# A change to a kernel

A Trainium2 kernel in raw Bass. Each change is traced through the code before it is run; then its result is given, and at the end why.

## The inputs

From the reference program:

~~~python
D_MODEL = 1024
BATCH = 1
SEQ = 512
DEPTH = 2
POOL_GROUPS = 4
POOL_GROUP_DIM = 64
POOL_WINDOWS = (2, 4, 8, 16)
D_POOL = POOL_GROUPS * POOL_GROUP_DIM
D_CONV = 256
CONV_WIDTH = 31
N_HEADS = 8
N_KV_HEADS = 2
HEAD_DIM = 64
D_ATTN = N_HEADS * HEAD_DIM
D_KV = N_KV_HEADS * HEAD_DIM
IDX_HEADS = 8
IDX_DIM = 64
TOPK_MAX = 256
Q_BLOCK = 128
ROPE_THETA = 10000.0
N_BRANCH = 3
IN_SIZES = (D_POOL, 2 * D_CONV, D_ATTN, D_KV, D_KV, IDX_HEADS * IDX_DIM, IDX_DIM, IDX_HEADS, N_BRANCH * D_MODEL)
D_IN = sum(IN_SIZES)
D_FF = 2816
FFN_CONV_WIDTH = 3
LN_EPS = 1e-5
DEEPNORM_ALPHA = (2 * DEPTH) ** 0.25
DEEPNORM_BETA = (8 * DEPTH) ** -0.25
GRID_W = 64
CTX_LEN = 256
N_EVEN = (DEPTH + 1) // 2
N_ODD = DEPTH // 2
EPS = 1e-6
RWKV_HEAD = 64
RWKV_HEADS = (3 * D_MODEL // 4) // RWKV_HEAD
RWKV_W = RWKV_HEADS * RWKV_HEAD
LORA_W = 64
LORA_A = 64
FOUR_GROUPS = 4
FOUR_W = D_MODEL - RWKV_W
FOUR_GROUP_W = FOUR_W // FOUR_GROUPS
MIX_W = RWKV_W + FOUR_W
RWKV_GN_EPS = 64e-5
def setup_inputs(seed=0):
    out = dict(first_inputs(seed))
    for name, value in second_inputs(seed + 1).items():
        if name != "x":
            out[name + "_2"] = value
    return out
def setup_inputs(seed=0):
    import zlib
    import numpy as np
    out = dict(_drawn_inputs(seed))
    spreads = {}
    factors = {'b_in': 4.073,
     'conv_dw_b': 5.036,
     'conv_ln_g': 8.0,
     'conv_ln_b': 8.0,
     'ffn_dw_b': 4.527,
     'ev_w2_2': 5.599,
     'ev_lnx_b_2': 4.477}
    for name, (base, spread) in spreads.items():
        noise = np.random.default_rng([zlib.crc32(name.encode()), seed]).standard_normal(out[name].shape)
        drawn = base * np.exp(spread * noise) if base else spread * noise
        out[name] = __import__('jax').numpy.asarray(drawn.astype(out[name].dtype))
    for name, factor in factors.items():
        out[name] = (out[name] * factor).astype(out[name].dtype)
    return out
~~~

## The kernel

This version passes the check below. Parts that the changes do not touch are left out, as marked.

~~~python
import math
from contextlib import ExitStack, contextmanager
import numpy as np
import concourse.bass as bass
from concourse import mybir
F32 = mybir.dt.float32
F32R = mybir.dt.float32r
I32 = mybir.dt.int32
ALU = mybir.AluOpType
ACT = mybir.ActivationFunctionType
AX_X = mybir.AxisListType.X
P = 128
# ... lines 13 to 34 left out
CH = 64
NCH = T2 // CH
# ... lines 37 to 48 left out
def const_table():
# ... lines 50 to 62 left out
    same = (p[:, None] // 64 == p[None, :] // 64).astype(float)
# ... lines 64 to 90 left out
    for b in (1, 2, 4, 8, 16, 32):
        off = (s // (2 * b) == q // (2 * b)) * (s // b != q // b)
# ... lines 93 to 103 left out
    widths, at = {}, 0
# ... lines 105 to 124 left out
CONSTS, CONST_AT = const_table()
class Used:
    sems, held, turn = [], None, 0
# ... lines 128 to 131 left out
def stage(nc, names, ahead=None):
    ctx = ExitStack()
    Used.turn = 1 - Used.turn
# ... lines 135 to 138 left out
    sems += [ctx.enter_context(nc.semaphore(f"{n}_{Used.turn}")) for n in names.split()]
# ... lines 140 to 157 left out
        self.engine, self.sem, self.count = engine, sem, 0
# ... lines 159 to 162 left out
def cols(ap, at, n=1):
# ... lines 164 to 170 left out
    for view, row, at in vectors:
# ... lines 172 to 181 left out
        last = nc.tensor.matmul(out[32 * j:32 * j + 32, :], mean_w[:, 0:32], x[:, n * j:n * j + n], start=start, stop=stop)
# ... lines 183 to 186 left out
        last = nc.tensor.matmul(banks[:, j, 0:strips.shape[1]], pick[ps, :], strips[ps, :], start=True, stop=True)
# ... lines 188 to 192 left out
class Deviation:
    NAMES = "dev_summed dev_safe dev_root dev_inverted dev_spread "
    COUNT = 5
    def __init__(self, nc, sems, psum, bank, first_bank, pick, strips, eps):
# ... lines 197 to 215 left out
def norm_stats(nc, x, sq, room, psum, common, eps, ahead):
    K, T = x.shape[1], x.shape[2]
# ... lines 218 to 272 left out
        V = self.nc.vector
# ... lines 274 to 290 left out
class Ring:
    def __init__(self, nc, ctx, name, landing, width, split=2):
        sb = lambda what, n, dt: ctx.enter_context(nc.sbuf_tensor(f"{name}_{what}", [P, n, width], dt))
# ... lines 294 to 300 left out
class Ahead:
    turn = 0
    def __init__(self, nc, ring, loads, split=0):
        Ahead.turn = (Ahead.turn + 1) % 3
        self.nc, self.ring, self.loads, self.split = nc, ring, loads, split
        self.held = ExitStack()
        self.sems = [self.held.enter_context(nc.semaphore(f"ahead{Ahead.turn}_landed{i}")) for i in range(ring.landing)]
# ... lines 308 to 320 left out
    def __init__(self, nc, sems, ring, loads, groups, psum, regions, raw_tiles=(), both=(), ahead=None, pieces=1, need=None):
# ... lines 322 to 326 left out
        self.psum, self.regions, self.need = psum, regions, need
# ... lines 328 to 346 left out
        at, width = self.regions[self.region_at[g] % len(self.regions)]
# ... lines 348 to 426 left out
        last = self.issue(pe, g, products, 0, raw, hi, lo, by_piece)
# ... lines 428 to 438 left out
        last = self.issue(pe, g, products[a:b], a, None, self.ring.hi[i], self.ring.lo[i], False)
# ... lines 440 to 449 left out
def block_of(at, k, n, left=0, width=None):
# ... lines 451 to 456 left out
class Modulation:
    NAMES = "rows_ready rows_taken mod_turned mod_taken "
    COUNT = 4
    def __init__(self, nc, sems, landed, w, tiles, places, silu, made_rows, mod, psum, row_bank, turned_bank, fold):
        self.nc, self.w, self.tiles, self.places, self.silu, self.made_rows, self.fold = nc, w, tiles, places, silu, made_rows, fold
        self.landed, self.mod = landed, mod
        self.ready, self.taken, self.turned, self.stored = sems
# ... lines 464 to 485 left out
    def take_rows(self, act, i):
        act.wait_ge(self.ready, i + 1)
        if i:
            act.wait_ge(self.turned, i)
        self.nc.scalar.activation(self.made_rows, self.rows, ACT.Identity).then_inc(self.taken, 1)
    def turn(self, pe, i):
        pe.wait_ge(self.taken, i + 1)
        if i:
            pe.wait_ge(self.stored, i)
        for c in range(MOD_TILE // P):
            last = self.nc.tensor.matmul(self.columns[:, 2 * c:2 * c + 2], self.made_rows[:, c * P:(c + 1) * P], self.fold, start=True, stop=True)
        last.then_inc(self.turned, 1)
    def store(self, dve, i):
        dve.wait_ge(self.turned, i + 1)
# ... lines 500 to 612 left out
    V, S = nc.vector, nc.scalar
# ... lines 614 to 753 left out
def attention(nc, l, q, kd, qi, ki, v, wi, o, psum, common, ring, loads, groups, evacuate, ahead):
    ident = common["ident"]
    with ExitStack() as ctx:
        sb = lambda name, shape: ctx.enter_context(nc.sbuf_tensor(f"{name}{l}", shape, F32))
# ... lines 758 to 773 left out
        with stage(nc, Products.names(ring, ahead) + names, ahead) as (block, sems):
# ... lines 775 to 777 left out
            bank = lambda b, n=512: psum[:, b * 512:b * 512 + n]
            score_bank = lambda n, width: bank(n % 2, width)
            logit_bank = lambda n, width: bank(2 + n % 2, width)
            half_of = lambda h: slice(64 * (h % 2), 64 * (h % 2) + 64)
# ... lines 782 to 788 left out
            def _(pe):
# ... lines 790 to 802 left out
                def turn(b, h):
                    n = b * HEADS + h
                    pe.wait_ge(normed, n + 1)
                    if n >= 1:
                        pe.wait_ge(turned_taken, n)
                    for s_ in range(b + 1):
                        last = nc.tensor.transpose(bank(6)[:, s_ * P:(s_ + 1) * P], prob[:, h, s_ * P:(s_ + 1) * P], ident)
                    last.then_inc(turned, 1)
                def values(b, n):
# ... lines 812 to 815 left out
                    for s_ in range(b + 1):
                        for e in range(2):
                            last = nc.tensor.matmul(bank(7, 2 * P)[64 * e:64 * e + 64, :], v[:, s_, 64 * n:64 * n + 64],
# ... lines 819 to 825 left out
                for b, h in places:
# ... lines 827 to 832 left out
                    if h >= 3:
                        turn(b, h - 3)
# ... lines 835 to 837 left out
            def _(act):
# ... lines 839 to 858 left out
                def take(b, h):
                    n = b * HEADS + h
                    act.wait_ge(turned, n + 1)
                    if b and h % 4 == 0:
                        act.wait_ge(pv_ready, 2 * (b - 1) + h // 4 + 1)
                    nc.scalar.activation(prob_t[:, h // 4, 0:b + 1, h % 4, :],
                                         bank(6, (b + 1) * P).rearrange("p (s n) -> p s n", n=P), ACT.Identity)\
# ... lines 866 to 879 left out
            def _(dve):
# ... lines 881 to 900 left out
                def peak(b, h):
                    n, S = b * HEADS + h, (b + 1) * P
                    dve.wait_ge(scores_ready, n + 1)
                    if b:
                        dve.wait_ge(turned, n - HEADS + 1)
# ... lines 906 to 916 left out
                def take_values(b, n):
                    done = 2 * b + n
                    dve.wait_ge(pv_ready, done + 1)
                    nc.vector.tensor_copy(o[:, 2 * n:2 * n + 2, b * P:(b + 1) * P],
                                          bank(7, 2 * P).rearrange("p (c n) -> p c n", c=2)).then_inc(o_taken, 1)
# ... lines 922 to 938 left out
def dense(nc, offset, n_k, moving, step=256, columns=None, start=True, stop=True):
    def product(k, i, which, part):
        def issue(raw, hi, lo, region):
            at = offset + k * step
            to = region[:, columns[0]:columns[1]] if columns else region
            return nc.tensor.matmul(to, (hi, lo)[which][:, at:at + P], moving(k)[part],
# ... lines 945 to 950 left out
    vectors, at, row = [], {}, 0
# ... lines 952 to 958 left out
        at[name] = row
# ... lines 960 to 967 left out
def begin(nc, w, table, common, psum, h, norm_columns, mod, places, dram, ahead):
    V, S, PE = nc.vector, nc.scalar, nc.tensor
    ident, mean_d = common["ident"], common["mean_d"]
    vectors, at = second_vectors(w)
# ... lines 972 to 974 left out
    with ExitStack() as ctx:
        sb = lambda name, shape, dt=F32: ctx.enter_context(nc.sbuf_tensor("start_" + name, shape, dt))
# ... lines 977 to 990 left out
        with stage(nc, names + Deviation.NAMES + Modulation.landing(tiles) + Modulation.NAMES) as (block, sems):
# ... lines 992 to 998 left out
            def transfer(engine, start):
                engine.wait_ge(rows_zeroed, 1)
                for view, tile, r, to in pieces[start::2]:
                    k, width = view.shape
                    engine.dma_start(rows[r:r + k, tile, to:to + width], view).then_inc(rows_landed, 16)
# ... lines 1004 to 1031 left out
            def _(pe):
# ... lines 1033 to 1062 left out
                part.turn(pe, 0)
                pe.wait_ge(centered, KD)
                dev.pe(pe)
                for i in range(1, tiles):
                    part.make(pe, i)
                    part.turn(pe, i)
# ... lines 1069 to 1099 left out
            def _(dve):
                chain = Chain(dve, step)
                def take_chunk(i, to):
                    dve.wait_ge(chunk_turned, i + 1)
                    V.tensor_copy(to, chunk_bank(i, to.shape[1])).then_inc(chunk_taken, 1)
# ... lines 1105 to 1151 left out
def first_block_layer(nc, ctx, l, w, h, gates, rstd, parts, common, psum, rope_dram, columns, last_norm, mod, mod_tiles, silu_dram, ring,
# ... lines 1153 to 1155 left out
    vectors, at = [], {}
# ... lines 1157 to 1159 left out
        at[name] = row
# ... lines 1161 to 1182 left out
    with ctx:
        sb = lambda name, shape: ctx.enter_context(nc.sbuf_tensor(f"{name}{l}", shape, F32))
# ... lines 1185 to 1194 left out
        with ExitStack() as inner:
# ... lines 1196 to 1225 left out
            turns_of = lambda g: [n for n, turn in enumerate(turns) if turn[0] == g]
            done_at = {w_: g for g, w_ in enumerate(what)}
            keys_copied, index_copied = done_at["qi", 1], done_at["qi", 3]
            def evacuate(g, region):
                kind, i = what[g]
                if kind in home:
                    to = home[kind](i)
                    rows_ = slice(0, to.shape[0])
                    return nc.scalar.activation(to, region[rows_, :], ACT.Identity, bias=col("b_" + kind, i)[rows_, :])
# ... lines 1235 to 1242 left out
            names = (Products.names(ring, tiles) + "rows_zeroed rows_landed rope_landed columns_turned columns_ready turned turn_taken "
                     "copies_landed step " + NormEnd.NAMES)
            with stage(nc, names, tiles) as (block, sems):
                s = Products(nc, sems, ring, loads, groups, psum, [(512 * b, 512) for b in ((0, 5, 1, 2, 3, 4) if l else range(6))], ahead=tiles)
                s.first = s.made + 1
                rows_zeroed, rows_landed, rope_landed, columns_turned, columns_ready, turned, turn_taken, copies_landed, step = s.more[:9]
                norm = NormEnd(nc, s.more[9:], h, rstd, *last_norm, parts)
                @block.sync
                def _(sp):
                    sp.wait_ge(rows_zeroed, 1)
                    for view, tile, r, to in pieces:
                        k, width = view.shape
                        sp.dma_start(rows[r:r + k, tile, to:to + width], view).then_inc(rows_landed, 16)
# ... lines 1256 to 1262 left out
                def _(pe):
                    first_two(pe, s, KD, 3, lambda c: norm.wait(pe, c))
                    for g in range(len(groups)):
# ... lines 1266 to 1272 left out
                        for n in turns_of(g - 1):
# ... lines 1274 to 1285 left out
                            last.then_inc(turned, 1)
# ... lines 1287 to 1310 left out
                def _(dve):
# ... lines 1312 to 1319 left out
                    def turn(n):
                        _, kind, x = turns[n]
                        k, made = x.shape[0], rotated[n % 2]
                        dve.wait_ge(turned, n + 1)
                        if kind == "wi":
                            nc.vector.tensor_copy(wi[:, :, :], made[:, 0:QB * HEADS].rearrange("p (b n) -> p b n", b=QB)).then_inc(turn_taken, 1)
                        elif kind == "v":
                            nc.vector.tensor_copy(v[:, :, :], made.rearrange("p (b n) -> p b n", b=QB)).then_inc(turn_taken, 1)
                        else:
                            chain.then(nc.vector.tensor_tensor(rope_t[0:k, n % 2, :], made[0:k, :], sin[0:k, :], ALU.mult))
                            chain.then(nc.vector.tensor_tensor(x, x, cos[0:k, :], ALU.mult))
                            nc.vector.tensor_tensor(x, x, rope_t[0:k, n % 2, :], ALU.add).then_inc(turn_taken, 1)
# ... lines 1332 to 1347 left out
                    for n in range(len(turns)):
                        turn(n)
# ... lines 1350 to 1354 left out
                    for i in range(2):
                        dve.wait_ge(s.by_act, s.evacuated(done_at[("pool", i)], "act"))
                        a, b = sums[:, 0, :], sums[:, 1, :]
                        for half in range(2):
                            ps = slice(64 * half, 64 * half + 64)
# ... lines 1360 to 1431 left out
LEVELS = (2, 4, 8, 16, 32)
def wide(psum, i):
    return psum[:, i * 1024 + 1024 - T2:(i + 1) * 1024]
def even_sums(nc, last_norm, mod, coef, room, sq, kept, kept_dram, h, xc, xc_dram, mus, stats, strips, at, psum, common, ahead):
    V, S = nc.vector, nc.scalar
# ... lines 1437 to 1443 left out
    with stage(nc, names) as (block, sems):
# ... lines 1445 to 1447 left out
        after = Deviation(nc, sems[17:], psum, 0, 4, common["strips"], next_roots, EPS2)
# ... lines 1449 to 1498 left out
        def _(dve):
# ... lines 1500 to 1523 left out
            V.tensor_tensor(chunks, chunks, row("ada_b", 3 * KD * DEPTH).unsqueeze(2).to_broadcast([P, 3 * KD * DEPTH, 2]), ALU.add).then_inc(biased, 1)
            dve.wait_ge(biased, 1)
            for l in range(DEPTH):
                pre, post = (row(name, KD * DEPTH)[:, KD * l:KD * (l + 1)].unsqueeze(1).to_broadcast([P, 2, KD]) for name in ("pre", "post"))
# ... lines 1528 to 1532 left out
def even_products(nc, w, u_dram, gates_dram, hn, gated, lora, w2, masks, parts, ring, loads, tables, raw, stats, mus, h, xc,
                  psum, common, coef, k_k, inv_norms, ahead):
    V, S, PE = nc.vector, nc.scalar, nc.tensor
# ... lines 1536 to 1538 left out
    spans = ((0, slice(CTX, T2), h), (1, slice(0, CTX), xc))
# ... lines 1540 to 1697 left out
def even_layer(nc, w, h, last_norm, mod, xc, xc_dram, kept, kept_dram, common, psum, columns, at, coef):
# ... lines 1699 to 1701 left out
    with ExitStack() as ctx:
        sb = lambda name, *shape: ctx.enter_context(nc.sbuf_tensor("second_" + name, [P, *shape], F32))
# ... lines 1704 to 1721 left out
def halves_matmul(nc, out, lhsT, rhs, start=True, stop=True, crossed=False):
    for hf in range(2):
        ps, to = slice(64 * hf, 64 * hf + 64), 1 - hf if crossed else hf
        last = nc.tensor.matmul(out[64 * to:64 * to + 64, :], lhsT[ps, :], rhs[ps, :], start=start, stop=stop)
    return last
def group_starts(d):
    order = chunk_order(d)
    return [min(order[4 * g:4 * g + 4]) for g in range(GROUPS)]
class Steps:
    NAMES = "p_ready p_taken u_ready u_taken s_ready state_ready state_scaled y_summed s_begun out_ready o_added "
    COUNT = 11
    PER_CHUNK = 4
    def __init__(self, nc, sems, i, buf, psum):
        self.nc, self.i, self.buf = nc, i, buf
        (self.p_ready, self.p_taken, self.u_ready, self.u_taken, self.s_ready, self.state_ready, self.state_scaled,
         self.y_summed, self.s_begun, self.out_ready, self.o_added) = sems
        self.order, self.starts = chunk_order(i % 2), group_starts(i % 2)
        self.p, self.u = (psum[:, 6 * 512 + CH * x:6 * 512 + CH * (x + 1)] for x in range(2))
        self.y, self.s = psum[:, 7 * 512:7 * 512 + 4 * CH], psum[:, 7 * 512 + 4 * CH:7 * 512 + 5 * CH]
        self.p_sb, self.u_sb, self.scaled = buf.put[:, 0, :], buf.put[:, 1, :], buf.put[:, 2, :]
    def v(self, k):
        return self.buf.v_tok[:, self.i // 2 % 2, self.order[k], :]
    def y_of(self, k):
        c = self.order[k] - self.starts[k // 4]
# ... lines 1746 to 1752 stand in the diff
    def begin_y(self, k):
        b, nc, n = self.buf, self.nc, self.order[k]
        last = halves_matmul(nc, self.y_of(k), self.u_sb, b.mats[:, slot_of(self.i, n), CH:2 * CH], start=True, stop=False)
        if k:
            last = halves_matmul(nc, self.y_of(k), b.st[:, k % 2, :], b.ar[:, self.i % 3, n, CH:], start=False, stop=False)
        last.then_inc(self.y_summed, 1)
    def end_y(self, pe, k):
        pe.wait_ge(self.y_summed, k + 1)
        last = halves_matmul(self.nc, self.y_of(k), self.v(k), self.buf.ntrk[:, slot_of(self.i, self.order[k]), CH:],
                             start=False, stop=True, crossed=True)
        if k % 4 == 3:
            last.then_inc(self.out_ready, 1)
    def pe(self, pe, what, k):
        b, nc = self.buf, self.nc
        n, g = self.order[k], k // 4
        slot = slot_of(self.i, n)
# ... lines 1769 to 1775 stand in the diff
        elif what == "u":
# ... lines 1777 to 1783 stand in the diff
            if k % 4 == 0 and g:
                pe.wait_ge(self.o_added, g)
                self.begin_s(k)
            pe.wait_ge(self.u_taken, k + 1)
            if k + 1 < NCH:
                self.begin_p(k + 1)
                pe.wait_ge(self.s_begun, k + 1)
                halves_matmul(nc, self.s, b.mats[:, slot, 2 * CH:3 * CH], self.u_sb, start=False, stop=True).then_inc(self.s_ready, 1)
# ... lines 1792 to 1794 left out
    def act(self, act, what, k):
        b, S = self.buf, self.nc.scalar
        if what == "p":
            if k:
                n = self.order[k]
                act.wait_ge(self.state_ready, k)
                S.activation(self.scaled, b.st[:, k % 2, :], ACT.Identity, scale=b.decay[:, self.i % 3, n:n + 1]).then_inc(self.state_scaled, 1)
            act.wait_ge(self.p_ready, k + 1)
            S.activation(self.p_sb, self.p, ACT.Identity).then_inc(self.p_taken, 1)
        elif what == "u":
            act.wait_ge(self.u_ready, k + 1)
            S.activation(self.u_sb, self.u, ACT.Identity).then_inc(self.u_taken, 1)
    def dve(self, dve, what, k):
        b, V = self.buf, self.nc.vector
        if what == "s" and k + 1 < NCH:
            decay = b.decay[:, self.i % 3, self.order[k]:self.order[k] + 1]
            dve.wait_ge(self.s_ready, k + 1)
            if k:
                dve.wait_ge(self.state_scaled, k)
                V.scalar_tensor_tensor(b.st[:, (k + 1) % 2, :], self.s, decay, self.scaled, ALU.mult, ALU.add).then_inc(self.state_ready, 1)
            else:
                V.tensor_scalar(b.st[:, 1, :], self.s, decay, None, ALU.mult).then_inc(self.state_ready, 1)
# ... lines 1817 to 1821 left out
    def due(self, slot, slots):
        turns = self.PER_CHUNK * NCH if self.i >= 0 else 0
        here = range(turns * slot // slots, turns * (slot + 1) // slots)
        return [("pus"[t % self.PER_CHUNK], t // self.PER_CHUNK) for t in here if t % self.PER_CHUNK < 3]
class Operands:
    def __init__(self, sb):
        self.ntrk, self.wb = sb("ntrk", SLOTS, 2 * CH), sb("wb", SLOTS, 2 * CH)
        self.mats = sb("mats", SLOTS, 4 * CH)
        self.ar, self.bk = sb("ar", 3, NCH, 2 * CH), sb("bk", 2, NCH, 2 * CH)
        self.v_tok = sb("v_tok", 2, NCH, CH)
        self.put, self.st = sb("put", 3, CH), sb("st", 2, CH)
# ... lines 1833 to 1840 left out
def rwkv(nc, w, u_dram, o_dram, common, psum, col, at, columns, masks, w2, lora, inv_norms):
    passes = 2 * RW_PAIRS
    with ExitStack() as ctx:
        sb = lambda name, *shape: ctx.enter_context(nc.sbuf_tensor("second_" + name, [P, *shape], F32))
        m0 = CONST_AT["upper"][0]
        mask = lambda name: masks[:, CONST_AT[name][0] - m0:sum(CONST_AT[name]) - m0]
# ... lines 1847 to 1850 left out
        buf = Operands(sb)
        y, off = sb("y", NCH, CH), sb("off", 2, 4, CH)
        omka = sb("omka", RW_PAIRS)
        NORM_LOADS = 16 * (4 + 4 - SPLIT[1][0] // (T2 // 4) + 1)
        V, S, PE, G = nc.vector, nc.scalar, nc.tensor, nc.gpsimd
# ... lines 1856 to 1858 left out
        eye = mask("eye64")
# ... lines 1860 to 1863 left out
        class Terms:
# ... lines 1865 to 1868 left out
            def __init__(self, sems, i, stores=None):
# ... lines 1870 to 1878 left out
                ar, bk = buf.ar[:, i % 3, :, :], buf.bk[:, i % 2, :, :]
                self.a_op, self.r_op, self.b_op, self.k_op = ar[:, :, 0:CH], ar[:, :, CH:], bk[:, :, 0:CH], bk[:, :, CH:]
                self.decay = buf.decay[:, i % 3, :]
                self.n_sums = 1 if self.d == 0 else 2
            def load(self, sp):
                if self.loads:
                    sp.dma_start(rkv[:, :, :], triple(self.p)).then_inc(self.rkv_landed, 16)
                if self.stores is not None:
                    sp.dma_start(o_dram[:, self.stores, :], buf.o[:, self.stores % 2, :]).then_inc(self.stored, 16)
                    sp.wait_ge(self.stored, 16)
            def pe(self, pe, phase, norms_landed=None):
                p, d = self.p, self.d
                ds_ = slice(64 * d, 64 * d + 64)
# ... lines 1892 to 1896 left out
                if phase == 3 and d == 0:
# ... lines 1898 to 1900 left out
                    for j, (lo_, hi_) in enumerate(SPLIT):
                        ps = slice(32 * j, 32 * j + 32)
# ... lines 1903 to 1908 left out
            def act(self, act, phase):
# ... lines 1910 to 1923 left out
                if phase == 7:
                    whole = CH - 1 if d == 0 else 0
                    act.wait_ge(self.exps_ready, 1)
                    S.activation(self.decay.unsqueeze(2), by_chunk(e1[:, :])[:, :, whole:whole + 1], ACT.Identity)
            def dve(self, dve, phase, chain):
                p, d = self.p, self.d
                o = buf.o[:, p % 2, :]
# ... lines 1931 to 1933 left out
                if phase == 2:
                    if d == 0:
                        V.tensor_tensor(e2[:, :], cum[:, :], sg[:, :], ALU.subtract).then_inc(self.sums_ready, 1)
                    else:
                        total = by_chunk(cum[:, :])[:, :, CH - 1:CH].to_broadcast([P, NCH, CH])
# ... lines 1939 to 1967 left out
            def pool(self, pool, phase):
                if phase == 6:
# ... lines 1970 to 1972 left out
                    G.tensor_tensor(self.r_op, by_chunk(r), by_chunk(e1[:, :]), ALU.mult)
                if phase == 8:
                    pool.wait_ge(self.k_ready, 1)
                    G.tensor_tensor(self.k_op, by_chunk(self.k[:, :]), by_chunk(e3[:, :]), ALU.mult)
# ... lines 1977 to 2009 left out
                    chain.then(V.tensor_scalar(omka[:, :], columns[:, at["k_a"]:at["k_a"] + RW_PAIRS], -1.0, 1.0, ALU.mult, ALU.add))
                    for phase in range(terms.phases):
                        terms.dve(dve, phase, chain)
        def products(i):
            p, d = divmod(i, 2)
            ar, bk, starts = buf.ar[:, i % 3, :, :], buf.bk[:, i % 2, :, :], group_starts(d)
# ... lines 2016 to 2022 stand in the diff
            taken_act_at = lambda n: n + 1 - taken(n).count("rel")
            slots = lambda g: slice(slot_of(i, starts[g]), slot_of(i, starts[g]) + 4)
            own = lambda g: slice(4 * g, 4 * g + 4)
            rounds = [(level, g) for level in range(len(LEVELS)) for g in range(GROUPS)]
            last_level = len(LEVELS) - 1
            UNIT_PLACES = 5
            PLACES = UNIT_PLACES + len(rounds) + 1
# ... lines 2030 to 2036 stand in the diff
                 w_added, wt_turned) = sems[:12]
                terms = Terms(sems[12:12 + Terms.COUNT], i + 1, p - 1 if d == 1 and p else None)
                rec = Steps(nc, sems[12 + Terms.COUNT:], i - 1, buf, psum)
                slots_of_steps = len(units) + 2 * (len(rounds) + 1)
                @block.sync
                def _(sp):
                    terms.load(sp)
                @block.tensor
                def _(pe):
# ... lines 2046 to 2048 left out
                    def steps(slot):
                        for what, k in rec.due(slot, slots_of_steps):
                            rec.pe(pe, what, k)
                    for n, (g, what) in enumerate(units):
                        if n >= 2:
                            pe.wait_ge(*((taken_dve, taken_dve_at(n - 2)) if units[n - 2][1] == "rel" else (taken_act, taken_act_at(n - 2))))
                        to = pair_of_banks(n, 2 * CH if what == "rel" else CH)
                        for c in range(4):
                            x, b_, k_ = starts[g] + c, slice(0, CH), slice(CH, 2 * CH)
                            if what == "v":
                                last = halves_matmul(nc, to[:, 1, c, :], v[:, x * CH:(x + 1) * CH], eye, crossed=True)
                            elif what == "tok":
                                halves_matmul(nc, to[:, 0, c, :], bk[:, x, b_], eye)
                                last = halves_matmul(nc, to[:, 1, c, :], bk[:, x, k_], eye, crossed=True)
                            else:
                                halves_matmul(nc, to[:, 0, c, :], bk[:, x, b_], ar[:, x, :])
                                last = halves_matmul(nc, to[:, 1, c, :], bk[:, x, k_], ar[:, x, :], crossed=True)
                        last.then_inc(unit_ready, 1)
                        steps(n)
                        for place in after_unit(n):
                            beside(place)
                    pe.wait_ge(taken_act, taken_act_at(len(units) - 1))
                    pe.wait_ge(taken_dve, 2 * GROUPS)
                    for n in range(len(rounds) + 1):
                        if n < len(rounds):
                            level, g = rounds[n]
                            pe.wait_ge(masked, n + 1)
                            if level == 0:
# ... lines 2077 to 2086 stand in the diff
                        if n:
# ... lines 2088 to 2100 stand in the diff
                def _(act):
                    def beside(place):
                        for phase in terms.due(place, PLACES):
                            terms.act(act, phase)
                    def steps(slot):
                        for what, k in rec.due(slot, slots_of_steps):
                            rec.act(act, what, k)
                    for n, (g, what) in enumerate(units):
                        if what == "tok":
                            act.wait_ge(unit_ready, n + 1)
                            dst = buf.mats[:, slots(g), 2 * CH:].rearrange("p c (b n) -> p b c n", b=2)
                            S.activation(dst, pair_of_banks(n, CH), ACT.Identity).then_inc(taken_act, 1)
                        elif what == "v":
                            act.wait_ge(unit_ready, n + 1)
                            S.activation(buf.v_tok[:, p % 2, starts[g]:starts[g] + 4, :], pair_of_banks(n, CH)[:, 1, :, :], ACT.Identity)\
                                .then_inc(taken_act, 1)
                        steps(n)
                        for place in after_unit(n):
                            beside(place)
                    for n in range(len(rounds) + 1):
# ... lines 2121 to 2127 stand in the diff
                @block.vector
                def _(dve):
                    chain = Chain(dve, terms.step)
                    def beside(place):
                        for phase in terms.due(place, PLACES):
                            terms.dve(dve, phase, chain)
# ... lines 2134 to 2142 stand in the diff
                            dve.wait_ge(unit_ready, n + 1)
                            V.tensor_tensor(buf.mats[:, slots(g), 0:2 * CH], made[:, 0, :, :], over(pair_mask), ALU.mult).then_inc(taken_dve, 1)
                            V.tensor_tensor(buf.ntrk[:, slots(g), :], made[:, 1, :, :], over(pair_mask), ALU.mult).then_inc(taken_dve, 1)
                        elif what == "tok" and g:
                            begin_w(g - 1)
                        steps(n)
                        for place in after_unit(n):
                            beside(place)
                    begin_w(GROUPS - 1)
                    for n in range(len(rounds) + 1):
                        steps(len(units) + 2 * n)
                        beside(UNIT_PLACES + n)
                        if n >= 2:
# ... lines 2156 to 2167 stand in the diff
                    def off_diagonal(n):
                        level, g = rounds[n]
                        if n >= 2:
                            pool.wait_ge(y_ready, n - 1)
                        G.tensor_tensor(off[:, n % 2, :, :], buf.mats[:, slots(g), 0:CH], over(f"{pre_t}{LEVELS[level]}"), ALU.mult)\
# ... lines 2173 to 2179 stand in the diff
                            off_diagonal(g)
                    for place in range(UNIT_PLACES):
                        for phase in terms.due(place, PLACES):
                            terms.pool(pool, phase)
                    for n in range(len(rounds) + 1):
                        if 2 <= n < len(rounds):
# ... lines 2186 to 2191 left out
        with stage(nc, "stored " + Steps.NAMES) as (block, sems):
            stored, rec = sems[0], Steps(nc, sems[1:], passes - 1, buf, psum)
# ... lines 2194 to 2206 left out
            def _(sp):
                sp.wait_ge(rec.o_added, GROUPS)
                sp.dma_start(o_dram[:, RW_PAIRS - 1, :], buf.o[:, (RW_PAIRS - 1) % 2, :]).then_inc(stored, 16)
                sp.wait_ge(stored, 16)
def over_chunks(nc, offset, order, parts, split, step):
    made = []
    for n, k in enumerate(order):
        for a, b in split:
            for i, (which, part) in enumerate(((0, 0), (0, 1), (1, 0))):
                def issue(raw, hi, lo, region, n=n, k=k, a=a, b=b, i=i, which=which, part=part):
                    at = offset + k * step
                    return nc.tensor.matmul(region[:, a:b], (hi, lo)[which][:, at:at + P], parts[part][:, k, a:b],
                                            start=n == 0 and i == 0, stop=n == len(order) - 1 and i == 2)
# ... lines 2220 to 2234 left out
def even_end(nc, w, tail, parts, ring, o_dram, h, xc, xc_dram, gates_dram, psum, common, col):
    V, S, PE = nc.vector, nc.scalar, nc.tensor
    gated, out, sq, u = tail.k, tail.k, tail.by_768, tail.u
    wo = w["ev_w_out_2"][0].rearrange("(k p) n -> p k n", p=P)
    order = [6, 7, 0, 1, 2, 3, 4, 5]
    loads = [[(block_of(0, KD, 256), wo[:, :, 256 * i:256 * i + 256])] for i in range(D // 256)]
    groups = [(m // 2, over_chunks(nc, m % 2 * P, order, parts, SPLIT, 256), "act") for m in range(KD)]
    names = ("fourier_landed gates_landed context_landed rows_landed mean_ready centered squared spread scaled gated_ready rounded "
             "rest " + " ".join(f"o_landed{c}" for c in range(RW_PAIRS)) + " " + Deviation.NAMES)
    with stage(nc, Products.names(ring) + names) as (block, sems):
# ... lines 2245 to 2313 left out
        def _(act):
            def round_(n):
                c = order[n]
# ... lines 2317 to 2339 left out
        def _(dve):
            def make_rest(n):
                dve.wait_ge(rounded, n + 1)
                c = order[n]
# ... lines 2344 to 2362 left out
def residual_and_sums(nc, tail, h, xc, psum, common, coef, ahead):
    V, S, PE = nc.vector, nc.scalar, nc.tensor
# ... lines 2365 to 2369 left out
        after = Deviation(nc, sems[9:], psum, 4, 4, common["strips"], tail.strips, EPS2)
# ... lines 2371 to 2410 left out
def odd_products(nc, w, tail, parts, ring, loads, h, xc, psum, common, coef, ahead):
    V, S, PE = nc.vector, nc.scalar, nc.tensor
# ... lines 2413 to 2449 left out
    with stage(nc, Products.names(ring, ahead) + names, ahead) as (block, sems):
# ... lines 2451 to 2458 left out
        seq, ctx_ = slice(CTX, T2), slice(0, CTX)
# ... lines 2460 to 2537 left out
def retention(nc, w, tail, ring, rows, strips, psum, common, lg, ahead):
    V, S, PE = nc.vector, nc.scalar, nc.tensor
    q, k, v, y = tail.q, tail.k, tail.v, tail.g
    chunks, ident = T2 // P, common["ident"]
    with ExitStack() as ctx:
        sb = lambda name, *shape: ctx.enter_context(nc.sbuf_tensor("retention_" + name, [P, *shape], F32))
# ... lines 2544 to 2550 left out
        with stage(nc, names) as (block, sems):
# ... lines 2552 to 2557 left out
            turned = psum[:, 0:T2].rearrange("p (c n) -> p c n", c=chunks)
# ... lines 2559 to 2563 left out
            repeated = lambda x: x.unsqueeze(1).to_broadcast([P, QB, P])
# ... lines 2565 to 2578 left out
            def _(pe):
                def turn(hd):
                    if hd:
                        pe.wait_ge(k_taken, hd)
                    for c in range(chunks):
                        last = PE.transpose(turned[:, c, :], k[:, hd, c * P:(c + 1) * P], ident)
                    last.then_inc(k_turned, 1)
# ... lines 2586 to 2596 left out
                def score(hd):
                    if hd:
                        pe.wait_ge(weighted, hd)
                    for b in range(QB):
                        ps = slice(b * P, (b + 1) * P)
                        last = PE.matmul(scores[:, ps], k[:, hd, CTX + b * P:CTX + (b + 1) * P], q[:, hd, ps], start=True, stop=True)
                    last.then_inc(scores_ready, 1)
                def outputs(hd):
# ... lines 2605 to 2609 left out
                    for b in range(QB):
                        ps = slice(b * P, (b + 1) * P)
# ... lines 2612 to 2619 left out
                turn(0)
                for hd in range(RET_HEADS):
                    if hd + 1 < RET_HEADS:
                        turn(hd + 1)
# ... lines 2624 to 2633 left out
            def _(act):
                def take_keys(hd):
# ... lines 2636 to 2638 left out
                    S.activation(k_tokens[:, hd % 2, :, :], turned, ACT.Identity).then_inc(k_taken, 1)
                def scale_values(hd):
                    for side in range(2):
                        to, of = v_scaled[:, hd % 2, :, side, :], v[:, :, hd * P:(hd + 1) * P]
                        near = slice(1, 5) if side == 0 else slice(2, 6)
                        S.activation(to[:, near, :], of[:, near, :], ACT.Identity, scale=v_scale(hd, side))
                        if side == 1:
                            S.activation(to[:, 0, :], of[:, 0, :], ACT.Identity, scale=v_scale(hd, 1))
                        S.activation(to[:, side, :], of[:, side, :], ACT.Identity, scale=v_scale(hd, 2 + side)).then_inc(v_ready, 1)
# ... lines 2648 to 2732 left out
def end_of_all(nc, w, out, tail, ring, rows, strips, parts, loads, h, psum, common, coef, ahead):
    V, S, PE = nc.vector, nc.scalar, nc.tensor
# ... lines 2735 to 2737 left out
    names = "spread scaled rounded rest_dve rest_pool normed updated updated_pool turned taken stored "
    after_names = Deviation.NAMES.replace("dev_", "after_")
    gain = coef[:, 1, 2, 0, :]
    with stage(nc, Products.names(ring, ahead) + names + Deviation.NAMES + after_names, ahead) as (block, sems):
        s = Products(nc, sems, ring, loads, groups, psum, [(512 * b, L) for b in (4, 5, 7)], ahead=ahead)
        s.first = s.made + 1
        spread, scaled, rounded, rest_dve, rest_pool, normed, updated, updated_pool, turned, taken, stored = s.more[:11]
        dev = Deviation(nc, s.more[11:16], psum, 6, 0, common["strips"], strips[:, 0, :], EPS2)
        after = Deviation(nc, s.more[16:], psum, 6, 0, common["strips"], strips[:, 1, :], EPS2)
# ... lines 2747 to 2766 left out
        def _(pe):
# ... lines 2768 to 2788 left out
            for c in range(KD):
# ... lines 2790 to 2794 left out
                last.then_inc(turned, 1)
        @block.scalar
        def _(act):
# ... lines 2798 to 2813 left out
            for c in range(KD):
                act.wait_ge(turned, c + 1)
# ... lines 2816 to 2834 left out
def second_block(nc, w, out, h, last_norm, mod, common, psum, kept_dram, xc_dram):
    with ExitStack() as ctx:
        sb = lambda name, shape: ctx.enter_context(nc.sbuf_tensor("second_" + name, shape, F32))
# ... lines 2838 to 2840 left out
        _, at = second_vectors(w)
# ... lines 2842 to 2863 left out
def program(nc, w, out):
    with ExitStack() as ctx:
        sb = lambda name, shape, dt=F32: ctx.enter_context(nc.sbuf_tensor(name, shape, dt))
        psum = ctx.enter_context(nc.psum_tensor("psum", [P, 8 * 512], F32))
# ... lines 2868 to 2905 left out
~~~

## The check

Each version is built for the chip and then run in the instruction-level simulator with its race detector on. The run must end, and the outputs must be finite and agree with the reference within bounds. A version can fail by a data race, a semaphore race, a deadlock, NaN or inf, wrong values, a read of memory that it has not written, or a refusal by the build. The simulator fills memory that was never written with NaN and refuses most reads of bytes that still belong to an earlier tile.

## Change 1, to the kernel above

~~~diff
--- before.py
+++ after.py
@@ -1746,7 +1746,9 @@
         return self.y[:, c * CH:(c + 1) * CH]
     def begin_p(self, k):
         return halves_matmul(self.nc, self.p, self.buf.ntrk[:, slot_of(self.i, self.order[k]), 0:CH], self.v(k),
-                             start=True, stop=k == 0, crossed=True)
+                             start=True, stop=k == 0, crossed=not self.turned(k))
+    def turned(self, k):
+        return (self.order[k] - self.starts[k // 4]) % 2 == 1
     def begin_s(self, k):
         lhsT = self.buf.mats[:, slot_of(self.i, self.order[k]), 3 * CH:]
         halves_matmul(self.nc, self.s, lhsT, self.v(k), start=True, stop=False, crossed=True).then_inc(self.s_begun, 1)
@@ -1769,7 +1771,8 @@
         if what == "p":
             if k:
                 pe.wait_ge(self.state_ready, k)
-                halves_matmul(nc, self.p, b.ar[:, self.i % 3, n, 0:CH], b.st[:, k % 2, :], start=False, stop=True).then_inc(self.p_ready, 1)
+                halves_matmul(nc, self.p, b.ar[:, self.i % 3, n, 0:CH], b.st[:, k % 2, :], start=False, stop=True,
+                              crossed=self.turned(k)).then_inc(self.p_ready, 1)
                 self.begin_y(k - 1)
             else:
                 self.begin_p(k).then_inc(self.p_ready, 1)
@@ -1777,7 +1780,7 @@
             if k:
                 self.end_y(pe, k - 1)
             pe.wait_ge(self.p_taken, k + 1)
-            halves_matmul(nc, self.u, b.wb[:, slot, 0:CH], self.p_sb).then_inc(self.u_ready, 1)
+            halves_matmul(nc, self.u, b.wb[:, slot, 0:CH], self.p_sb, crossed=self.turned(k)).then_inc(self.u_ready, 1)
             if k + 1 < NCH and (k % 4 or not g):
                 self.begin_s(k)
         else:
@@ -2016,7 +2019,6 @@
             pair_mask = "upper" if d == 0 else "lower"
             pre_t = "up" if d == 0 else "lo"
             over = lambda name: mask(name).unsqueeze(1).to_broadcast([P, 4, mask(name).shape[1]])
-            bank = lambda b, n: psum[:, b * 512:b * 512 + 4 * n].rearrange("p (c n) -> p c n", n=n)
             units = [(g, what) for g in range(GROUPS) for what in ("rel", "tok")] + [(g, "v") for g in range(GROUPS) if d == 0]
             taken = lambda n: [w for _, w in units[:n + 1]]
             taken_dve_at = lambda n: 2 * taken(n).count("rel")
@@ -2030,7 +2032,11 @@
             after_unit = lambda n: range(UNIT_PLACES * n // len(units), UNIT_PLACES * (n + 1) // len(units))
             pair_of_banks = lambda n, width: psum[:, 1024 * (n % 2):1024 * (n % 2 + 1)].rearrange("p (b x) -> p b x", b=2)[:, :, 0:4 * width]\
                 .rearrange("p b (c n) -> p b c n", n=width)
-            bank_y, bank_w = lambda n: bank(n % 2, CH), lambda n: bank(2 + n % 2, CH)
+            bank_y, bank_w = (pair_of_banks(n, CH)[:, :, 0:2, :] for n in range(2))
+            straight = lambda x, g, to: x[:, slots(g).start:slots(g).start + 4:2, to]
+            turned = lambda x, g, to, hf: x[64 * hf:64 * hf + 64, slots(g).start + 1:slots(g).start + 4:2, to]
+            by_bank = lambda x: x.rearrange("p (c b) n -> p b c n", b=2)
+            T, W = slice(0, CH), slice(CH, 2 * CH)
             names = "unit_ready taken_act taken_dve wt_scaled wt_begun w_begun masked y_ready y_taken w_ready w_added wt_turned "
             with stage(nc, names + Terms.NAMES + Steps.NAMES) as (block, sems):
                 (unit_ready, taken_act, taken_dve, wt_scaled, wt_begun, w_begun, masked, y_ready, y_taken, w_ready,
@@ -2077,10 +2083,11 @@
                                 pe.wait_ge(w_begun, g + 1)
                             else:
                                 pe.wait_ge(w_added, n - 2)
-                            if n >= 2:
-                                pe.wait_ge(y_taken, n - 1)
+                            if n:
+                                pe.wait_ge(y_taken, n)
                             for c in range(4):
-                                last = halves_matmul(nc, bank_y(n)[:, c, :], off[:, n % 2, c, :], buf.wb[:, slots(g).start + c, CH:])
+                                last = halves_matmul(nc, bank_y[:, c % 2, c // 2, :], off[:, n % 2, c, :], buf.wb[:, slots(g).start + c, CH:],
+                                                     crossed=c % 2 == 1)
                             last.then_inc(y_ready, 1)
                         steps(len(units) + 2 * n)
                         beside(UNIT_PLACES + n)
@@ -2088,13 +2095,14 @@
                             level, g = rounds[n - 1]
                             s0 = slots(g).start
                             pe.wait_ge(y_taken, n)
-                            if n > 2:
-                                pe.wait_ge(w_added, n - 2)
+                            if n > 1:
+                                pe.wait_ge(w_added, n - 1)
                             if level:
                                 pe.wait_ge(wt_turned, n - GROUPS)
                             for c in range(4):
                                 wt, y_ = buf.wb[:, s0 + c, 0:CH], y[:, own(g).start + c, :]
-                                last = halves_matmul(nc, bank_w(n)[:, c, :], *((wt, y_) if level < last_level else (y_, wt)))
+                                last = halves_matmul(nc, bank_w[:, c % 2, c // 2, :], *((wt, y_) if level < last_level else (y_, wt)),
+                                                     crossed=level < last_level and c % 2 == 1)
                             last.then_inc(w_ready, 1)
                         steps(len(units) + 2 * n + 1)
                 @block.scalar
@@ -2121,7 +2129,7 @@
                         if n < len(rounds):
                             level, g = rounds[n]
                             act.wait_ge(y_ready, n + 1)
-                            S.activation(y[:, own(g), :], bank_y(n), ACT.Identity).then_inc(y_taken, 1)
+                            S.activation(by_bank(y[:, own(g), :]), bank_y, ACT.Identity).then_inc(y_taken, 1)
                         steps(len(units) + 2 * n)
                         beside(UNIT_PLACES + n)
                         steps(len(units) + 2 * n + 1)
@@ -2134,9 +2142,14 @@
                     def steps(slot):
                         for what, k in rec.due(slot, slots_of_steps):
                             rec.dve(dve, what, k)
+                    def turn(g, to, of):
+                        V.transpose(straight(buf.wb, g, to), straight(buf.wb, g, of))
+                        for hf in range(2):
+                            last = V.transpose(turned(buf.wb, g, to, hf), turned(buf.wb, g, of, 1 - hf))
+                        return last
                     def begin_w(g):
                         dve.wait_ge(wt_begun, g + 1)
-                        V.transpose(buf.wb[:, slots(g), CH:], buf.wb[:, slots(g), 0:CH]).then_inc(w_begun, 1)
+                        turn(g, W, T).then_inc(w_begun, 1)
                     for n, (g, what) in enumerate(units):
                         if what == "rel":
                             made = pair_of_banks(n, 2 * CH)
@@ -2156,12 +2169,12 @@
                             level, g = rounds[n - 2]
                             if level < last_level:
                                 dve.wait_ge(w_added, n - 1)
-                                V.transpose(buf.wb[:, slots(g), 0:CH], buf.wb[:, slots(g), CH:]).then_inc(wt_turned, 1)
+                                turn(g, T, W).then_inc(wt_turned, 1)
                         if n:
                             level, g = rounds[n - 1]
                             dve.wait_ge(w_ready, n)
                             w_ = buf.wb[:, slots(g), CH:] if level < last_level else buf.wb[:, slots(g), 0:CH]
-                            V.tensor_tensor(w_, w_, bank_w(n), ALU.add).then_inc(w_added, 1)
+                            V.tensor_tensor(by_bank(w_), by_bank(w_), bank_w, ALU.add).then_inc(w_added, 1)
                         steps(len(units) + 2 * n + 1)
                 @block.gpsimd
                 def _(pool):
@@ -2173,7 +2186,11 @@
                             .then_inc(masked, 1)
                     for g in range(GROUPS):
                         pool.wait_ge(taken_dve, 2 * g + 1)
-                        G.tensor_tensor(buf.wb[:, slots(g), 0:CH], buf.mats[:, slots(g), 0:CH], over(pre_t + "1"), ALU.mult).then_inc(wt_scaled, 1)
+                        beside_it = mask(pre_t + "1").unsqueeze(1).to_broadcast([P, 2, CH])
+                        G.tensor_tensor(straight(buf.wb, g, T), straight(buf.mats, g, T), beside_it, ALU.mult)
+                        for hf in range(2):
+                            last = G.tensor_tensor(turned(buf.wb, g, T, 1 - hf), turned(buf.mats, g, T, hf), beside_it[64 * hf:64 * hf + 64, :, :], ALU.mult)
+                        last.then_inc(wt_scaled, 1)
                         pool.wait_ge(wt_scaled, g + 1)
                         G.tensor_tensor(buf.wb[:, slots(g), 0:CH], buf.wb[:, slots(g), 0:CH], over("eye64"), ALU.add).then_inc(wt_begun, 1)
                         if g < 2:
~~~

### Trace

1. The hunks in order.
- `begin_p`: crossing of `self.p` (bank 6) becomes `not self.turned(k)`; `turned` is true for odd chunks of a group.
- Step "p": the closing matmul into `self.p` is crossed on odd chunks.
- Step "u": the matmul into `self.u` from `wb[:, slot, 0:CH]` is crossed on odd chunks.
- `bank` is removed.
- `bank_y` becomes banks 0 and 1, `bank_w` banks 2 and 3, each one fixed view; new views `straight`, `turned`, `by_bank`, `T`, `W`.
- PE y round: `y_taken` wait goes from `n - 1` to `n`; odd chunks go crossed into bank 1.
- PE w round: `w_added` wait goes from `n - 2` to `n - 1`; odd chunks go to bank 3, crossed below the last level.
- ACT copies `bank_y` into `by_bank(y)`.
- DVE `turn`: three transposes replace one, in `begin_w` and in the rounds.
- DVE add reads `bank_w` and takes `w_` through `by_bank`.
- Pool: three multiplies into `wb` replace one; the last increments `wt_scaled`.

2. Views. `pair_of_banks(0, CH)` is `[P, 2, 4, 64]` over banks 0 and 1; the slice `0:2` leaves `[P, 2, 2, 64]`. PE writes chunk c at `[c % 2, c // 2]`: c=0 at (0,0), 1 at (1,0), 2 at (0,1), 3 at (1,1). `by_bank` splits the chunk axis as `(c b)`, chunk = 2c + b, so (1,0) is chunk 1 and (0,1) chunk 2. The maps agree, and all four places are written before each read.

3. Layout for an odd chunk, with heads A (partitions 0–63) and B (64–127).
- Pool puts A's masked block into T at half 1: T is swapped. The `eye64` add covers both halves.
- `turn(g, W, T)` writes W half hf from T half 1−hf: W is natural.
- y round: `off` and W are natural, the output is crossed: y is swapped.
- w round below the last level: T and y are both swapped, the crossed output is natural and is added to W.
- `turn(g, T, W)` makes T swapped again.
- Last level: `(y_, wt)` both swapped, not crossed, added to the swapped T.
- Steps: the original `begin_p` crossed, giving a natural p; uncrossed it gives a swapped p. The state term, natural, is crossed to match. The u matmul takes swapped `wb` and swapped `p_sb`, crossed: u is natural.
The parity in `Steps.turned` is `order[k] - starts[k // 4]`, and `slots(g)` starts at `slot_of(i, starts[g])`; `slot_of` is left out. The arithmetic holds together on the printed lines.

4. Is the single `bank_y` overwritten early? Round n waits `y_taken >= n`, which is ACT's copy of round n−1. n=0 follows `pe.wait_ge(taken_act, ...)` and `pe.wait_ge(taken_dve, 2 * GROUPS)`, which release the unit banks. ACT's copy n waits `y_ready >= n + 1`. Writer and reader alternate.

5. `bank_w`: at trip n PE makes w round n−1 and waits `w_added >= n - 1`, the add of round n−2. At n=1 no wait is needed; at n=2 it needs 1; at the last trip n = len(rounds) it needs len(rounds) − 1. DVE's add at its trip m waits `w_ready >= m` and brings `w_added` to m, so PE's trip n needs DVE's trip n−1, whose w was issued at PE's trip n−1. No cycle among these lines. The step waits interleave by slot: DVE's add at trip n−1 sits after `steps(len(units) + 2(n-1))`, which PE has passed.

6. Do the two halves of one `halves_matmul` collide? They go from row halves 0 and 1 to different partition halves, so different quadrants. Within a bank all chunks of a round now share one crossing: bank 0 straight, bank 1 crossed; in a round each quadrant is fed by one row tile. In bank 6, an odd chunk's `begin_p` (uncrossed) feeds partitions 0–63 from rows 0–63, and the closing crossed matmul feeds them from rows 64–127. Between them stands `pe.wait_ge(self.state_ready, k)`; `state_ready` follows `s_ready`, raised by a matmul issued after `begin_p(k + 1)`, and matmuls complete in program order. The u matmul waits `p_taken`, and the next `begin_p` waits `u_taken`, so the row-tile changes are fenced.

7. DVE `turn`: the straight transpose writes even slots, the two others write odd slots at separate halves; reads are in the other column range. The three touch disjoint bytes. Each has one input, so no two-input quadrant rule applies. The increment sits on the last; the VectorE queue is a strict FIFO, and the consumers are PE waits on `w_begun` and `wt_turned`. This place looks covered.

8. Pool operand legality. `G.tensor_tensor(turned(buf.wb, g, T, 1 - hf), turned(buf.mats, g, T, hf), beside_it[64 * hf:64 * hf + 64])`: both inputs start at 64·hf, which meets the equal-start check on SBUF inputs (NCC_IBIR297). The output starts at 64·(1−hf). Whether the build accepts a GpSimd output shifted by 64 partitions, the Trainium skill does not say. No operand is in PSUM.

9. Pool ordering. Three writes, one increment:
- first: even slots of `wb` T, partitions 0–127, no increment;
- hf=0: reads partitions 0–63, writes odd slots at 64–127, no increment;
- hf=1: reads 64–127, writes odd slots at 0–63, `last.then_inc(wt_scaled, 1)`.
Then `pool.wait_ge(wt_scaled, g + 1)` and the `eye64` add, which reads and writes all four slots on all 128 partitions. Does the one increment cover the first two writes? The Trainium skill, "GPSIMD Engine Reference", states that a core starts the next instruction as soon as its share of the previous one is done, and that an instruction completes when all eight cores report reads and writes done, idle cores included. Each core is FIFO, so a core reports on the third instruction only after its share of the first two. On that reading the increment comes last. The remaining doubt is the shifted write: which core carries the 64-partition move, and whether its write has drained when the third instruction completes, is not stated. The writes among the three are disjoint, so only this read-after-write is exposed.

10. The reads of `mats` T stay behind `taken_dve >= 2g + 1`. No new semaphores or tensors appear. The removed `bank` served the two replaced lambdas; other uses would lie in lines left out.

11. Weighing. Layout, bank maps and the tightened waits close. No fault is certain on the printed lines. The riskiest new access is the `eye64` add reading the shifted Pool write of hf=0, closed by `pool.wait_ge(wt_scaled, g + 1)` through per-core order; next is a build refusal of the partition-shifted Pool or transpose output. The forecast is a pass, with moderate confidence.

Verdict before the run: it passes the check (chance of passing: 62 in 100).

### Result

The version failed with a data race.

~~~text
RaceCondition: Serialization hazard (Pool instruction with Q7 core 4 writing SBUF partitions 64-79 then Pool instruction with Q7 core 0 writing SBUF partitions 64-79): the earlier instruction is Pool instruction #273 and engine Pool is only synchronized with Pool instructions through #272 when the current instruction issues; two Q7 cores both reading, or both writing, the same 16 SBUF partitions at the same time can corrupt data and hang the Pool engine (seen on trn2 hardware). Make the Pool engine wait for the earlier instruction's completion before it issues the current one.
Earlier instruction:
I-18229 :  PL TensorTensor wait:S[taken_dve_0]>=1 out=[dt.float32@second_wb_set:[[3072, 128], [256, 2], [1, 64]]] in=[dt.float32@second_mats_set:[[6144, 128], [512, 2], [1, 64]], dt.float32@second_masks_set+320:[[1088, 128], [0, 2], [1, 64]]] op=AluOpType.mult 
Current instruction:
I-18230 :  PL TensorTensor out=[dt.float32@second_wb_set+196736:[[3072, 64], [256, 2], [1, 64]]] in=[dt.float32@second_mats_set+256:[[6144, 64], [512, 2], [1, 64]], dt.float32@second_masks_set+320:[[1088, 64], [0, 2], [1, 64]]] op=AluOpType.mult 
~~~

## Trying a fix

The earlier instruction, I-18229, is Pool's straight multiply. It covers 128 partitions, so core 4 writes 64-79. The current one, I-18230, is the `hf=0` multiply. Its output offset 196736 is 64 * 3072 + 128: partition 64, first odd slot. Cores count from the operand's start, so core 0 writes 64-79. I-18230 carries no wait, and Pool is synchronized only through #272 while I-18229 is #273. The new `turned(buf.wb, g, T, 1 - hf)` multiply sets it off; step 9 checked only the `eye64` read. The `hf=1` reads from partition 64 have the same slip. A repair must complete the straight multiply before both. One wait ahead of the loop suffices: the two half multiplies use matching cores, and `eye64` already waits.

~~~diff
--- before.py
+++ after.py
@@ -2188,9 +2188,10 @@
                         pool.wait_ge(taken_dve, 2 * g + 1)
                         beside_it = mask(pre_t + "1").unsqueeze(1).to_broadcast([P, 2, CH])
-                        G.tensor_tensor(straight(buf.wb, g, T), straight(buf.mats, g, T), beside_it, ALU.mult)
+                        G.tensor_tensor(straight(buf.wb, g, T), straight(buf.mats, g, T), beside_it, ALU.mult).then_inc(wt_scaled, 1)
+                        pool.wait_ge(wt_scaled, 2 * g + 1)
                         for hf in range(2):
                             last = G.tensor_tensor(turned(buf.wb, g, T, 1 - hf), turned(buf.mats, g, T, hf), beside_it[64 * hf:64 * hf + 64, :, :], ALU.mult)
                         last.then_inc(wt_scaled, 1)
-                        pool.wait_ge(wt_scaled, g + 1)
+                        pool.wait_ge(wt_scaled, 2 * g + 2)
                         G.tensor_tensor(buf.wb[:, slots(g), 0:CH], buf.wb[:, slots(g), 0:CH], over("eye64"), ALU.add).then_inc(wt_begun, 1)
                         if g < 2:
~~~

The straight multiply now raises `wt_scaled` to 2g + 1, and Pool waits for it before either half multiply. The last half raises it to 2g + 2, which the `eye64` add awaits. Each later increment follows the previous wait, so the counts cannot race. The new risk is a `wt_scaled` wait in a left-out line, which is unlikely. The first error may have hidden another in the crossed matmuls or the shifted transposes, but their layouts agree on the printed lines. A pass is likely. Chance of passing: 83 in 100.

The patched version passed the check.

The pass confirms that one completion wait after the straight multiply clears the reported hazard and that the new counts `2 * g + 1` and `2 * g + 2` agree; the patched version was not run on a chip. The patch cures the fault, keeps the whole change, and gives up the overlap of the straight multiply with the half multiplies. No run tested the `hf=1` reads alone. "step 9 checked only the `eye64` read" is false: it also called the writes "disjoint". "A repair must complete the straight multiply" is too strong: another split of the multiplies over the cores or the engines might also serve.

## Why change 1 failed

The deciding rule comes from the message: two Q7 cores must not both read, or both write, the same 16 partitions at once. The unit is partitions, not bytes, so disjoint slots give no cover. The Trainium skill, "GPSIMD Engine Reference", adds that consecutive Pool instructions are no barrier between cores. Before the change one multiply spanned all partitions, so each core kept its own. The message says that two cores on the same 16 partitions at once can corrupt data and hang the Pool engine, as seen on trn2 hardware.

The trace in hindsight. Step 9 reached the three Pool writes and dismissed the pair: "The writes among the three are disjoint, so only this read-after-write is exposed." It took disjoint bytes as enough for two unsynchronised Pool writes. The same step had listed both ranges, "partitions 0–127, no increment" and "reads partitions 0–63, writes odd slots at 64–127, no increment", and had cited that a core starts the next instruction without waiting for the others. Its open doubt, "which core carries the 64-partition move", was the right question, but it was applied to the `eye64` add alone. Step 11 therefore ranked the wrong access as riskiest, and its "No fault is certain on the printed lines" was false: the straight multiply and the `hf=0` multiply stand on printed lines with no wait between them. The build refusal that steps 8 and 11 feared did not occur: the partition-shifted Pool outputs and transposes stand in the patched version, which passed.

To carry over. When a change gives a GpSimd instruction an operand that starts on other partitions than those of its neighbours, list which Q7 core, counted from the operand's start partition, reads or writes which 16 partitions in it and in the Pool instructions that may still be running beside it. Two cores both reading, or both writing, the same partitions need a completion wait between the instructions, even where the bytes are disjoint.
